# A change to a kernel

A Trainium2 kernel in raw Bass. Each change is traced through the code before it is run; then its result is given, and at the end why.

## The inputs

From the reference program:

~~~python
D_MODEL = 1024
BATCH = 1
SEQ = 256
DEPTH = 1
SSM_GROUP = 16
SSM_STATE = 64
SSM_WIDTH = D_MODEL // 2
SSM_GROUPS = SSM_WIDTH // SSM_GROUP
HEAD_DIM = 64
N_HEADS = D_MODEL // HEAD_DIM
N_KV = N_HEADS // 4
HPG = N_HEADS // N_KV
ATTN_WIDTH = N_HEADS * HEAD_DIM
KV_WIDTH = N_KV * HEAD_DIM
CMP_BLOCK = 32
CMP_STRIDE = 16
CMP_HIDDEN = 4 * HEAD_DIM
SLC_BLOCK = 64
SLC_TOPK = 16
WINDOW = 512
Q_CHUNK = 64
FORCED_SCORE = 1e4
IN_WIDTH = ATTN_WIDTH + 6 * KV_WIDTH + 3 * N_HEADS + SSM_WIDTH + 2 * D_MODEL
N_GROUPS = 4
EXP_PER_GROUP = 8
N_EXPERTS = N_GROUPS * EXP_PER_GROUP
TOPK_IN_GROUP = 2
D_EXPERT = D_MODEL // 4
MOE_BLOCK = 128
EPS = 1e-6
NEG = -1e30
GRID_W = 64
CTX_LEN = 256
NA_HEADS = 8
NA_WIN_R = 8
NA_WIN_C = 16
GQA_HEADS = 8
GQA_KV_HEADS = 2
Q_BLOCK = 128
ROPE_THETA = 10000.0
N_EXPERTS_2 = 32
TOP_K = 4
D_FF = D_MODEL
SWIGLU_LIMIT = 7.0
SWIGLU_ALPHA = 1.702
EXPERT_BLOCK = 128
NORM_EPS = 1e-6
NA_WIDTH = NA_HEADS * HEAD_DIM
IN_COLS = sum(IN_SPLITS)
def setup_inputs(seed=0):
    out = dict(first_inputs(seed))
    for name, value in second_inputs(seed + 1).items():
        if name != "x":
            out[name + "_2"] = value
    return out
def setup_inputs(seed=0):
    import zlib
    import numpy as np
    out = dict(_drawn_inputs(seed))
    spreads = {}
    factors = {'ada_b': 2.86,
     'norm1_g': 8.0,
     'ssm_lam_re': 8.0,
     'ssm_lam_im': 3.211,
     'ssm_log_dt': 3.302,
     'ssm_b_re': 4.525,
     'ssm_b_im': 6.224,
     'ssm_c_re': 5.281,
     'ssm_c_im': 4.282,
     'nsa_cmp_pos': 8.0,
     'norm2_g': 2.701,
     'moe_b_group': 8.0,
     'moe_b_expert': 7.041,
     'g_pre_mix_2': 2.766,
     'g_post_ffn_2': 4.008,
     'rpb_2': 4.691,
     'g_qnorm_2': 4.212,
     'g_knorm_2': 6.384,
     'b_router_2': 3.074,
     'b_gu_2': 8.0,
     'b_dn_2': 8.0}
    for name, (base, spread) in spreads.items():
        noise = np.random.default_rng([zlib.crc32(name.encode()), seed]).standard_normal(out[name].shape)
        drawn = base * np.exp(spread * noise) if base else spread * noise
        out[name] = __import__('jax').numpy.asarray(drawn.astype(out[name].dtype))
    for name, factor in factors.items():
        out[name] = (out[name] * factor).astype(out[name].dtype)
    return out
~~~

## The kernel

This version passes the check below. Parts that the changes do not touch are left out, as marked.

~~~python
from contextlib import ExitStack
import numpy as np
import concourse.bass as bass
from concourse import mybir
F32 = mybir.dt.float32
BF16 = mybir.dt.bfloat16
I32 = mybir.dt.int32
ALU = mybir.AluOpType
ACT = mybir.ActivationFunctionType
AX = mybir.AxisListType
P = 128
T = 256
D = 1024
KD = D // P
TT = T // P
HD = 64
NCMP = 15
EPS = 1e-6
NEG = -1e30
# ... lines 20 to 26 stand in the diff
SIN2PI = 6.283185
MAGIC = 1.5 * 2.0 ** 23
CONST = {}
def constants():
    p = np.arange(P)
    parts = {}
# ... lines 33 to 43 left out
    parts["time"] = np.broadcast_to(np.arange(T + 1)[None, :], (P, T + 1))
# ... lines 45 to 47 left out
    c0 = np.clip(col - 8, 0, 48)
    kc = np.arange(64)
    parts["namask"] = np.where((kc[None, :] >= c0[:, None]) & (kc[None, :] < c0[:, None] + 16), 0.0, NEG)
    nf = 16
    freqs = 10000.0 ** (-np.arange(nf) / nf)
    row, cl = t // 64, t % 64
# ... lines 54 to 59 left out
    at, cols = 0, []
    for name, a in parts.items():
        CONST[name] = (at, a.shape[1])
        at += a.shape[1]
# ... lines 64 to 66 left out
NCONST = CONST_ARRAY.shape[1]
# ... lines 68 to 73 left out
def tiles(I):
    dense = np.empty((len(DENSE), P, SLOT), np.float32)
    for i, (name, at, rows, n) in enumerate(DENSE):
        dense[i] = I[name][:, at:at + n].reshape(rows // P, P, n).transpose(1, 0, 2).reshape(P, SLOT)
    out = {"dense_dram": dense}
    for name in ("moe_w_gate", "moe_w_up", "moe_w_down"):
        a = I[name]
        out[f"in_{name}_dram"] = np.ascontiguousarray(a.reshape(E, -1, P, a.shape[2]).transpose(0, 2, 1, 3)).reshape(E, P, SLOT)
    return out
def packed(I):
# ... lines 84 to 87 left out
    for at, name in ((0, "ada_b"), (48, "norm1_g"), (56, "norm2_g"), (64, "final_g"), (72, "nsa_cmp_pos"), (104, "c"),
                     (112, "c_2"), (120, "c_ctx_2")):
        rows(0, at, name)
    for at, name in ((0, "b_mod_2"), (48, "g_pre_mix_2"), (56, "g_post_mix_2"), (64, "g_pre_ffn_2"), (72, "g_post_ffn_2")):
        rows(1, at, name)
    for at, name in ((0, "ssm_lam_re"), (16, "ssm_lam_im"), (48, "ssm_d")):
# ... lines 94 to 101 left out
    by_rows = lambda a: a.reshape(-1, P, a.shape[-1]).transpose(1, 0, 2)
# ... lines 103 to 109 left out
class Counts:
# ... lines 111 to 117 left out
    def nth(self, sem, key):
        return 1 if self.known is None else self.known[self.names[id(sem)], key]
def program(nc, A, const, ssm, tables, out, known):
    counts = Counts(known)
    mark, nth = counts.mark, counts.nth
    with ExitStack() as ctx:
        def sb(name, shape, dt=F32):
            return ctx.enter_context(nc.sbuf_tensor(name, shape, dt))
# ... lines 126 to 132 left out
        def cst(name, a=None, b=None):
            at, n = CONST[name]
            return K[:, at + (a or 0):at + (n if b is None else b)]
# ... lines 136 to 139 left out
        hN = sb("hN", [P, TT, D])
# ... lines 141 to 157 left out
        ps = ctx.enter_context(nc.psum_tensor("ps", [P, 8, 512], F32))
        def carve(at, *shape):
            n = int(np.prod(shape))
            assert at + n <= ARENA, (at, n)
            v = arena[:, at:at + n]
            if len(shape) == 2:
                v = v.rearrange("p (a b) -> p a b", b=shape[1])
            if len(shape) == 3:
                v = v.rearrange("p (a b c) -> p a b c", b=shape[1], c=shape[2])
            return v
        hflat = hT[:, :, :].rearrange("p a b -> p (a b)")
        xtok = hflat[:, 0:TT * D].rearrange("p (t h c) -> p t h c", h=2, c=512)
# ... lines 170 to 172 left out
        class Lay:
            def __init__(self, at=0):
                self.at = at
            def __call__(self, *shape):
                v = carve(self.at, *shape)
                self.at += int(np.prod(shape))
# ... lines 179 to 190 left out
        kcmp = hN[:, 0, :].rearrange("p (g t) -> p g t", t=T)
        vcmp = hN[:, 1, :].rearrange("p (g t) -> p g t", t=T)
# ... lines 193 to 219 left out
        mgd = hN[:, :, :].rearrange("p a b -> p (a b)").rearrange("p (k t) -> p k t", t=T)
# ... lines 221 to 237 left out
        qbN = L3(TT, 512)
        qt1 = L3(TT, 512)
        qt2 = L3(TT, 512)
        kbN = L3(4, P)
        kt1 = L3(4, P)
        M = Lay()
# ... lines 244 to 250 stand in the diff
        ysF, ysM = M(512), M(512)
        xsM1 = biasB[:, 0:1024].rearrange("p (k s) -> p k s", s=P)
        ysF1, ysM1 = biasB[:, 1024:2048], biasB[:, 2048:3072]
        glu = M(512)
        lin = M(512)
        sg = M(512)
        act = M(512)
        actT = M(4, P)
        esel16 = [M(SLOTS[2] // 2).bitcast(BF16), M(SLOTS[2] // 2).bitcast(BF16)]
        zero16 = M(256).bitcast(BF16)
        lg = M(TT, 36)
        le = M(TT, E)
        Am = M(TT, E)
        Wt = M(TT, E + 4)
        sel = M(TT, E + 8)
        t1 = M(E * E)
        t2 = M(E * E)
        gx = M(TT, 8)
        m8 = M(TT, 8)
        rt = M(TT, 16)
        crow = M(4, E)
# ... lines 272 to 275 left out
        def chunk(key, src, *shape):
            chunks.append((key, src, shape))
# ... lines 278 to 288 left out
        for i, (n, c, at) in enumerate(IN1):
# ... lines 290 to 302 left out
        chunk(("glu", 0), wcols("ssm_w_glu", 0, 512, 512), 4, 512)
# ... lines 304 to 315 left out
        for n, c, at in IN2:
# ... lines 317 to 331 left out
        def slot_ap(i, shape):
            v = ring[:, i % RING, 0:int(np.prod(shape))]
            return v.rearrange("p (a b) -> p a b", b=shape[1])
# ... lines 335 to 338 left out
        def load(sp, key, i, src, shape):
            if i >= RING:
                sp.wait_ge(freed, i - RING + 1)
            sp.dma_start(slot_ap(i, shape), src).then_inc(full[i % RING], 16)
# ... lines 343 to 358 left out
        S = {(n, kind): {x: sem(f"moe{n}_{kind}_{x}") for x in STEPS} for n in (1, 2) for kind in ("first", "more")}
        used2 = sem("moe2_rows_used")
        gates_used = sem("moe1_gate_weights_used")
        def run_experts(eng, n, further, first, begin=lambda *_: None):
# ... lines 363 to 374 left out
        def mm(*a, start, stop, **k):
            ins = nc.tensor.matmul(*a, start=start, stop=stop, **k)
            if pending[0] and start and not stop:
                ins.then_inc(freed, pending[0])
                pending[0] = 0
            return ins
        @block.sync
        def _(sp):
            sp.dma_start(K[:, :], const[:, :]).then_inc(const_in, 16)
            for i in range(n1):
                key, src, shape = chunks[i]
                load(sp, key, i, src, shape)
            def load_moe1(group, wait):
                for j in range(3 * GROUP[1]):
                    wait(j)
                    src = A["moe_w_" + ("gate", "up", "down")[j // 4]][bass.ds(group * 4 + j % 4, 1)].rearrange("e p c -> p (e c)")
                    i = moe1_at + j
                    sp.dma_start(ring[:, i % RING, :], src).then_inc(full[i % RING], 16)
            s1, s2 = S[1, "first"], S[2, "first"]
            def free1(j, groups):
                sp.wait_ge((gates_used, s1["hidden"], s1["down"])[j // 4], groups)
# ... lines 396 to 398 left out
            for i in range(n1, len(chunks)):
                key, src, shape = chunks[i]
# ... lines 401 to 406 left out
                sp.dma_start(slot_ap(at, shape), src).then_inc(full[at % RING], 16)
            def load_moe2(e, wait):
                for j in range(12):
                    i = moe2_at + j
                    wait(i, j)
                    if j < 8:
                        src = A["w_gu_2"][bass.ds(e, 1), j * P:(j + 1) * P, :].rearrange("e p c -> p (e c)")
                        sp.dma_start(ring[:, i % RING, :], src).then_inc(full[i % RING], 16)
                    else:
                        src = A["w_dn_2"][bass.ds(e, 1), (j - 8) * 256:(j - 7) * 256, :].rearrange("e (k p) c -> p (e k) c", p=P)
                        sp.dma_start(slot_ap(i, (2, D)), src).then_inc(full[i % RING], 16)
            def free2(e, j):
                if j == 7:
                    sp.wait_ge(s2["hidden"], e)
                elif j == 11:
                    sp.wait_ge(s2["down"], e)
# ... lines 423 to 433 left out
        def _(g):
            g.wait_ge(madeA, nth(madeA, "cols"))
            for kv in range(2):
                g.wait_ge(emptied, nth(emptied, ("p1", 6 + kv)))
                for c in range(16):
                    b = blocks[kv][c]
                    src = (kcmp, vcmp)[kv][:, :, 2 * c:2 * c + 16 * 14 + 1:16]
# ... lines 441 to 445 left out
            g.dma_start(hN[:, :, :], A["ctx_2"].rearrange("(a p) d -> p a d", p=P)).then_inc(ctx_in, 16)
            for tt in range(TT):
                if tt == 1:
                    g.wait_ge(filled, nth(filled, ("S", 2, 3)))
                for h in range(8):
                    for r in range(2):
                        row = 2 * tt + r
                        src = bass.AP(tensor=A["rpb_2"].tensor, offset=h * 465 + (7 - row) * 31 + 15 - 63,
                                      ap=[[1, 64], [31, 4], [1, 64]])
                        g.dma_start(nab2[64 * r:64 * r + 64, h, :].rearrange("p (a b) -> p a b", b=64), src).then_inc(bias_in[tt], 16)
# ... lines 456 to 459 left out
            g.wait_ge(madeA, nth(madeA, ("hN", 2)))
# ... lines 461 to 466 left out
        def _(pe):
# ... lines 468 to 721 left out
            def router_constant(n):
                wr, nr, rbias, sh = routers[n]
# ... lines 724 to 776 left out
            w = weights(pe, ("glu", 0))
# ... lines 778 to 819 left out
            def moe_front(n):
# ... lines 821 to 824 left out
                last.then_inc(filled, mark(filled, ("hN", n)))
# ... lines 826 to 833 left out
                for tt in range(TT):
                    mm(ps[:, 1, 128 + tt * E:128 + (tt + 1) * E], cst("before"), Am[:, tt, :], start=True, stop=tt == 0)
# ... lines 836 to 840 left out
                pe.wait_ge(madeA, nth(madeA, ("hN", n)))
                for b in ((4,) if n == 1 else (4, 5, 6)):
                    mm(ps[:, b, :], zero16[:, 0:P], zero16, start=True, stop=True)
            def gather_group(s, onehot):
                for k in range(KD):
                    for tt in range(TT):
                        last = mm(ps[:, 2 * (k // 4), (k % 4) * P:(k % 4 + 1) * P], hN[:, tt, k * P:(k + 1) * P], onehot[:, tt, :],
                                  start=tt == 0, stop=tt == 1)
                last.then_inc(s["gathered"], 1)
# ... lines 850 to 856 stand in the diff
                for k in range(4):
                    for tt in range(TT):
                        d = (4 * half + k) * P
                        last = mm(ps[:, 0, k * P:(k + 1) * P], hN[:, tt, d:d + P], onehot[:, tt, :], start=tt == 0, stop=tt == 1)
                last.then_inc(s["gathered"], 1)
            def spread_turn(s, onehot, bank, at):
# ... lines 863 to 865 left out
            def scatter_group(s, ys, onehotT):
                for k in range(KD):
                    last = mm(ps[:, 4 + k // 2, (k % 2) * T:(k % 2 + 1) * T], ys[:, k * P:(k + 1) * P], onehotT,
                              start=False, stop=False, skip_group_check=True)
                last.then_inc(s["scattered"], 1)
            def scatter(s, ys, onehotT):
                for tt in range(TT):
                    for h in range(2):
                        r = 64 * h
                        last = mm(ps[:, 4 + 2 * tt + h, :], onehotT[r:r + 64, tt * P:(tt + 1) * P], ys[r:r + 64, :],
# ... lines 876 to 882 stand in the diff
                i = moe1_at + 3 * GROUP[1] * u + j
                pe.wait_ge(full[i % RING], it * 32 + 16 * (i // RING + 1))
                return slot_ap(i, shape)
            def hidden_group(it, u, s, xs, first):
                for n in range(2):
                    w = [group_tile(it, u, 4 * n + x, (KD, 256)) for x in range(4)]
                    for k in range(KD):
                        for x in range(4):
                            last = mm(ps[32 * x:32 * x + 32, 1, n * 256:(n + 1) * 256], xs[:, k, x * 32:(x + 1) * 32],
                                      w[x][:, k, :], start=k == 0, stop=k == KD - 1)
                    if n == 0 and first:
                        last.then_inc(gates_used, 1)
                last.then_inc(s["hidden"], 1)
            def down_group(it, u, s):
                w = [group_tile(it, u, 8 + x, (2, D)) for x in range(4)]
                for half in range(2):
                    for f in range(2):
                        for x in range(4):
                            last = mm(ps[32 * x:32 * x + 32, 3 * half, :], actT[:, f, x * 32:(x + 1) * 32],
                                      w[x][:, f, half * 512:(half + 1) * 512], start=f == 0, stop=f == 1)
                last.then_inc(s["down"], 1)
            def rows2(e, j):
# ... lines 905 to 911 stand in the diff
                           start=True, stop=False)
                for k in range(KD):
                    w = rows2(e, k)
                    for n in range(2):
                        for r in range(2):
                            last = mm(ps[64 * r:64 * r + 64, 1 + n, :], xs[:, k, :], w[:, n, r * 512:(r + 1) * 512],
# ... lines 918 to 926 stand in the diff
                    w = rows2(e, 8 + f // 2)
# ... lines 928 to 935 stand in the diff
                def further(it, u, p, q, b):
                    pe.wait_ge(s["ys"], p + 1)
                    pe.wait_ge(x["gather_onehot"], q + 1)
                    gather_group(x, ohgM)
                    pe.wait_ge(x["xs"], q * 2 + 2)
                    hidden_group(it, u, x, xsM1, False)
# ... lines 942 to 948 stand in the diff
                    pe.wait_ge(x["ys"], q + 1)
                    scatter_group(x, ysM1, ohtM)
                def first(it, u, p):
                    hidden_group(it, u, s, xsP, True)
                    pe.wait_ge(s["gather_onehot"], p + 2)
                    pe.wait_ge(s["ys"], p + 1)
                    gather_group(s, ohgF)
# ... lines 956 to 962 stand in the diff
                    pe.wait_ge(s["xs"], p * 2 + 4)
                    down_group(it, u, s)
                def begin(it, u, p):
                    pe.wait_ge(s["xs"], p * 2 + 2)
                    pe.wait_ge(s["spread"], p + 1)
# ... lines 968 to 970 left out
                run_experts(pe, 1, further, first, begin)
                pe.wait_ge(s["ys"], E // GROUP[1] + 1)
                pe.wait_ge(s["spread"], E // GROUP[1] + 1)
                scatter_group(s, ysF1, ohtF[1])
            def moe2():
                s, x = S[2, "first"], S[2, "more"]
# ... lines 977 to 996 stand in the diff
                    pe.wait_ge(s["ys"], e + 1)
                    scatter(s, ysF, ohtF[(u + 1) % 2])
                    if u == 1:
# ... lines 1000 to 1009 stand in the diff
                    pe.wait_ge(s["spread_onehot"], e + 1)
                pe.wait_ge(s["gather_onehot"], 1)
                for half in range(2):
                    if half == 1:
                        pe.wait_ge(s["xs"], 1)
                    gather_half(s, ohgF, half)
                pe.wait_ge(madeV, nth(madeV, ("tables", 2)))
                run_experts(pe, 2, further, first, begin)
                pe.wait_ge(s["ys"], E + 1)
                pe.wait_ge(s["spread"], E + 1)
                scatter(s, ysF, ohtF[1])
# ... lines 1021 to 1027 left out
            for tt in range(TT):
                for k in range(KD):
                    last = transpose(ps[:, 1 + tt * 2 + k // 4, (k % 4) * P:(k % 4 + 1) * P], hN[:, tt, k * P:(k + 1) * P])
# ... lines 1031 to 1130 left out
            pe.wait_ge(madeV, nth(madeV, "bias16"))
# ... lines 1132 to 1135 left out
        def _(act_):
            a = nc.scalar.activation
            act_.dma_start(hN[:, :, :], A["x"].rearrange("(a p) d -> p a d", p=P)).then_inc(xin, 16)
# ... lines 1139 to 1142 left out
            def sqrt(key, dst):
                act_.wait_ge(madeV, nth(madeV, ("var", key)))
                a(dst, dst, ACT.Sqrt).then_inc(madeA, mark(madeA, ("std", key)))
            def square(key, src):
                a(hT[:, :, T:2 * T], src, ACT.Square).then_inc(madeA, mark(madeA, ("sq", key)))
            def four_banks(dst_of):
                for tt in range(TT):
                    for q in range(2):
                        src = ps[:, 1 + tt * 2 + q, :]
# ... lines 1152 to 1172 left out
            def mod_columns(g):
                act_.wait_ge(filled, nth(filled, ("mod columns", g)))
                src = ps[:, 2, :].rearrange("p (b m c) -> p m b c", m=4, c=32)
# ... lines 1176 to 1224 left out
            for i, (n, c, _) in enumerate(IN1):
                if n in ("u", "q"):
                    dst = (uT if n == "u" else qT)[:, 2 * c:2 * c + 2, :]
                    take(lambda b: copy(dst, two(b), 0.125 if n == "q" else 1.0))
                elif n in ("kslc", "kwin"):
                    dst = kslc if n == "kslc" else kwin
# ... lines 1231 to 1316 left out
            def gate_products(n):
                for i in range(gate_at[0], gate_at[0] + n):
                    if i % (2 * KD) == 2 * KD - 1:
# ... lines 1320 to 1322 left out
                        dst = mgd[:, 2 * c:2 * c + 2, :] if x == 0 else hT[:, 2 * c:2 * c + 2, T:2 * T]
                        copy(dst, ps[:, 7, :].rearrange("p (m t) -> p m t", t=T)).then_inc(emptied, mark(emptied, ("gate", group)))
# ... lines 1325 to 1340 left out
            def moe_front(n):
# ... lines 1342 to 1346 left out
                act_.wait_ge(filled, nth(filled, ("hN", n)))
                for j, bank in enumerate((0, 2, 3, 4)):
                    tt, q = j // 2, j % 2
                    last = a(hN[:, tt, q * 512:(q + 1) * 512], ps[:, bank, :], ACT.Identity, scale=rtok[:, tt:tt + 1])
# ... lines 1351 to 1354 left out
                last.then_inc(madeA, mark(madeA, ("hN", n)))
                act_.wait_ge(madeV, nth(madeV, ("shifted", n)))
                last = a(Wt[:, :, 0:E], le[:, :, :], ACT.Exp)
                if n == 1:
                    last = a(rt[:, :, 0:4], gx[:, :, 0:4], ACT.Exp)
                last.then_inc(madeA, mark(madeA, ("exp", n)))
# ... lines 1361 to 1367 stand in the diff
                        d = 4 * half + k
                        last = a(dst[:, d, :], ps[:, bank, k * P:(k + 1) * P], ACT.Identity, scale=gs[:, d:d + 1], bias=sh[:, d:d + 1])
                    last.then_inc(s["xs"], 1)
                def block_of(s, q, onehotT, second=None):
                    if second is not None:
                        act_.wait_ge(s["hidden"], q)
                        half_out(s, 0, xsP, 0)
# ... lines 1375 to 1380 stand in the diff
                        act_.wait_ge(s["gathered"], q + 1)
                        half_out(s, 1, xsP, 2)
                    act_.wait_ge(s["turned"], q)
                    copy(actT.rearrange("p a b -> p (a b)")[:, 0:w], ps[:, 3, 0:w]).then_inc(s["actT"], 1)
                    if second is not None:
                        act_.wait_ge(s["gathered"], second * 2 + 4)
                        half_out(s, 1, xsP, 0)
                    act_.wait_ge(s["spreadT"], q)
                    copy(onehotT, ps[:, 3, T:2 * T] if n == 1 else ps[:, 1, 0:T]).then_inc(s["spread"], 1)
                if n == 2:
                    for half in range(2):
                        act_.wait_ge(s["gathered"], half + 1)
                        half_out(s, half, xsP, 0)
                else:
                    act_.wait_ge(s["gathered"], 1)
                    half_out(s, 1, xsP, 2)
                act_.wait_ge(madeV, nth(madeV, ("tables", n)))
                run_experts(act_, n, lambda it, u, e, q, b: block_of(x, q + 1, ohtM),
# ... lines 1399 to 1471 left out
        def _(v):
            V = nc.vector
            tt_, ts, stt = V.tensor_tensor, V.tensor_scalar, V.scalar_tensor_tensor
            def B(x, n):
                return x[:, :, None].broadcast_to([P, x.shape[1], n])
            def over(x, n):
                return x[:, None, :].broadcast_to([P, n, x.shape[1]])
            def rms(key, bank, dst, n=D):
                v.wait_ge(filled, nth(filled, ("ss", key)))
                ts(dst, ps[:, bank, 0:T], 1.0 / n, EPS, ALU.mult, ALU.add).then_inc(madeV, mark(madeV, ("var", key)))
# ... lines 1482 to 1504 left out
            def step(ins):
                v.drain()
# ... lines 1507 to 1519 left out
            stt(gain[:, 0, :], mod1[:, 8:16], 1.0, cols[:, 0, 48:56], ALU.add, ALU.mult).then_inc(madeV, mark(madeV, "gain1"))
# ... lines 1521 to 1560 left out
            def fraction(j):
# ... lines 1562 to 1566 left out
                stt(f, cst("time", 0, T), th, f, ALU.mult, ALU.subtract).then_inc(madeV, mark(madeV, ("fr", j)))
# ... lines 1568 to 1605 left out
            def maxima(n, i, u):
# ... lines 1607 to 1610 left out
                dst = stat[:, i % 2, 0:ns].rearrange("p (a s) -> p a s", a=2)
                V.tensor_reduce(dst, sc[:, :, :, 0:m], AX.X, ALU.max, negate=True).then_inc(madeV, mark(madeV, ("mx", n, i)))
# ... lines 1613 to 1628 left out
            def bias(tt):
                v.wait_ge(bias_in[tt], 256)
                x = nab2[:, :, :].rearrange("p h (r c) -> p (h r) c", c=64)
                tt_(x, x, over(cst("namask"), 32), ALU.add).then_inc(madeV, mark(madeV, ("bias", tt)))
# ... lines 1633 to 1649 left out
            def router_constant(n):
                wr, nr, gs = routers[n]
# ... lines 1652 to 1655 left out
            def clear_tables(n):
                V.memset(zero16, 0.0)
                V.memset(sel[:, :, E:E + 8], 0.0)
                V.memset(Wt[:, :, E:E + 4], 0.0)
# ... lines 1660 to 1673 left out
            stt(gain[:, 1, :], mod1[:, 32:40], 1.0, cols[:, 0, 56:64], ALU.add, ALU.mult)
            stt(gain[:, 2, :], mod2[:, 8:16, 0], 1.0, cols[:, 1, 48:56], ALU.add, ALU.mult)
            stt(gain[:, 3, :], mod2[:, 8:16, 1], 1.0, cols[:, 1, 48:56], ALU.add, ALU.mult)
            tt_(gain[:, 4, :], mod2[:, 16:24, 0], cols[:, 1, 56:64], ALU.mult)
            stt(gain[:, 5, :], mod2[:, 32:40, 0], 1.0, cols[:, 1, 64:72], ALU.add, ALU.mult)
# ... lines 1679 to 1683 left out
            for c in range(4):
                v.wait_ge(filled, nth(filled, ("tm", c)))
                for m in range(2):
                    k = 2 * c + m
                    last = stt(xT[:, k, :], ps[:, 4 + c, m * T:(m + 1) * T], mod1[:, 16 + k:17 + k], xT[:, k, :], ALU.mult, ALU.add)
                last.then_inc(madeV, mark(madeV, ("xf", 1, c)))
            def each(x, n):
                return x[:, :, None].broadcast_to([P, x.shape[1], n])
            def top_groups():
# ... lines 1693 to 1697 left out
                step(tt_(y, other, mine, ALU.is_equal))
                flat = lambda x: x[:, 0:TT * 16].rearrange("p (t i) -> p t i", i=16)
                step(tt_(flat(t2), flat(t2), over(cst("earlier"), TT), ALU.mult))
                step(tt_(x, x, y, ALU.add))
                step(V.tensor_reduce(gx[:, :, 4:8], x, AX.X, ALU.add))
                step(ts(gx[:, :, 4:8], gx[:, :, 4:8], 0.5, NEG, ALU.is_ge, ALU.mult))
# ... lines 1704 to 1706 left out
            def top_experts(kth):
# ... lines 1708 to 1712 left out
                tt_(gt, le, each(m8[:, :, kth - 1], E), ALU.is_gt)
                step(tt_(eq, le, each(m8[:, :, kth - 1], E), ALU.is_equal))
                V.tensor_reduce(rt[:, :, 12], gt, AX.X, ALU.add)
                step(V.tensor_tensor_scan(cum, cst("restart"), t2[:, 0:TT * E], 0.0, ALU.mult, ALU.add))
                step(tt_(cum.rearrange("p (t e) -> p t e", e=E), cum.rearrange("p (t e) -> p t e", e=E), each(rt[:, :, 12], E), ALU.add))
                step(stt(t2[:, 0:TT * E], cum, kth + 0.5, t2[:, 0:TT * E], ALU.is_lt, ALU.mult))
                tt_(Am[:, :, :], gt, eq, ALU.add).then_inc(madeV, mark(madeV, ("chosen", 1 if kth == 2 else 2)))
            def moe_front(n):
                nr = routers[n][1]
                v.wait_ge(filled, nth(filled, ("router", n)))
                ts(stok[:, :], ps[:, 1, 128:128 + TT], 1.0 / D, EPS, ALU.mult, ALU.add).then_inc(madeV, mark(madeV, ("var", n)))
# ... lines 1724 to 1726 left out
                for tt in range(TT):
                    last = stt((lg if n == 1 else le)[:, tt, 0:nr], ps[:, 1, tt * 64:tt * 64 + nr], rtok[:, tt:tt + 1],
# ... lines 1729 to 1734 left out
                if n == 1:
                    tt_(gx[:, :, 0:4], gx[:, :, 0:4], each(rt[:, :, 8], 4), ALU.subtract)
                tt_(le[:, :, :], le[:, :, :], each(m8[:, :, 0], E), ALU.subtract).then_inc(madeV, mark(madeV, ("shifted", n)))
                v.drain()
                v.wait_ge(filled, nth(filled, ("places", n)))
                places = ps[:, 1, 128:128 + TT * E].rearrange("p (t e) -> p t e", e=E)
                step(stt(sel[:, :, 0:E], places, 1.0, Am[:, :, :], ALU.add, ALU.mult))
            def block_tables(n):
                N = E if n == 2 else E // 4
                cnt = ps[0:1, 1, 256:256 + E]
                c0, c1 = crow[0:1, 0, 0:N], crow[0:1, 1, 0:N]
# ... lines 1746 to 1752 stand in the diff
                step(tt_(c1, c1, c0, ALU.subtract))
                V.tensor_copy(tabI[0:1, 0, 0:N], c0)
                V.tensor_copy(tabI[0:1, 1, 0:N], c1).then_inc(madeV, mark(madeV, ("tables", n)))
            def shares(n):
                v.wait_ge(madeA, nth(madeA, ("exp", n)))
                step(tt_(Wt[:, :, 0:E], Wt[:, :, 0:E], Am[:, :, :], ALU.mult))
                V.tensor_reduce(rt[:, :, 10], Wt[:, :, 0:E], AX.X, ALU.add)
                if n == 1:
                    step(V.tensor_reduce(rt[:, :, 11], rt[:, :, 0:4], AX.X, ALU.add))
                    step(tt_(rt[:, :, 10], rt[:, :, 10], rt[:, :, 11], ALU.mult))
                v.drain()
                step(V.reciprocal(rt[:, :, 10], rt[:, :, 10]))
                step(tt_(Wt[:, :, 0:E], Wt[:, :, 0:E], each(rt[:, :, 10], E), ALU.mult))
# ... lines 1766 to 1772 stand in the diff
                    return table[:, :, bass.ds(g * 4, 4)][:, :, :, None].broadcast_to([P, TT, 4, SLOTS[1]])
                def gather_onehot(s, dst, g, slots, pair=1):
                    if n == 1:
                        last = tt_(dst.rearrange("p a (x s) -> p a x s", s=SLOTS[1]), of_slots(slots), of_group(sel, g), ALU.is_equal)
# ... lines 1777 to 1783 stand in the diff
                        d4 = dst.rearrange("p a (x s) -> p a x s", s=SLOTS[1])
                        step(tt_(d4, of_slots(slots), of_group(sel, g), ALU.is_equal))
# ... lines 1786 to 1801 stand in the diff
                    last.then_inc(s["xs"], 1)
                def ys_out(s, dst, dst1):
                    if n == 1:
                        V.tensor_copy(dst1[:, 0:512], ps[:, 0, :])
                        V.tensor_copy(dst1[:, 512:1024], ps[:, 3, :]).then_inc(s["ys"], 1)
                    else:
                        V.tensor_copy(dst, ps[:, 3, :]).then_inc(s["ys"], 1)
# ... lines 1809 to 1830 stand in the diff
                    pair_out(x, xsM1) if n == 1 else xs_out(x, xsM)
                    units(x, q + 1)
                    v.wait_ge(x["down"], q + 1)
                    ys_out(x, ysM, ysM1)
                def first(it, u, e):
                    units(s, e + 1)
                    if n == 1:
                        v.wait_ge(s["gathered"], e + 2)
                        pair_out(s, xsP)
                        gather_onehot(s, ohgF, e + 2, slots0)
                    else:
                        select(esel16[(u + 1) % 2], e + 1)
# ... lines 1843 to 1847 left out
                    v.wait_ge(s["down"], e + 1)
                    ys_out(s, ysF, ysF1)
                gather_onehot(s, ohgF, 0, slots0, 1 if n == 1 else 2)
                V.memset(rt[:, :, 13:14], 0.0).then_inc(s["ys"], 1)
                V.memset(crow[:, 3, 0:1], 0.0).then_inc(s["spread"], 1)
                block_tables(n)
                if n == 2:
                    select(esel16[0], 0)
                else:
                    v.wait_ge(s["gathered"], 1)
                    pair_out(s, xsP)
# ... lines 1859 to 1862 left out
                run_experts(v, n, further, first)
# ... lines 1864 to 1866 left out
            for k in range(KD):
                last = stt(xT[:, k, :], ps[:, 4 + k // 2, (k % 2) * T:(k % 2 + 1) * T], mod1[:, 40 + k:41 + k], xT[:, k, :], ALU.mult, ALU.add)
# ... lines 1869 to 1882 left out
            ts(rn[:, 0:24], rn[:, 0:24], 1.0 / HD, EPS, ALU.mult, ALU.add).then_inc(madeV, mark(madeV, ("var", "heads")))
# ... lines 1884 to 1890 left out
            for x, x1, x2, nh in ((qbN, qt1, qt2, 8), (kbN, kt1, qt2, 2)):
                for tt in range(TT):
                    h3 = lambda y: y[:, tt, 0:nh * HD].rearrange("p (h d) -> p h d", d=HD)
                    h5 = lambda y: y[:, tt, 0:nh * HD].rearrange("p (h a b c) -> p h a b c", a=2, b=2, c=16)
                    tt_(h3(x1), h3(x), over(cst("ropecos", tt * HD, (tt + 1) * HD), nh), ALU.mult)
                    sn = cst("ropesin", tt * HD, (tt + 1) * HD).rearrange("p (a b c) -> p a b c", a=2, b=2)
# ... lines 1897 to 1906 left out
            step(V.tensor_copy(bias16[0:96], bias32[0:96]))
            for r in (64, 32):
                step(tt_(bias32[0:r], bias32[0:r], bias16[0:r], ALU.subtract))
                last = V.tensor_copy(bias16[0:r], bias32[0:r])
                step(last)
            last.then_inc(madeV, mark(madeV, "bias16"))
# ... lines 1913 to 1932 left out
            ts(stok[:, :], stok[:, :], 1.0 / D, EPS, ALU.mult, ALU.add).then_inc(madeV, mark(madeV, ("var", "postf")))
# ... lines 1934 to 1948 left out
def kernel(**inputs):
# ... lines 1950 to 1961 left out
    for _ in range(2):
        nc = _bacc.Bacc("TRN2", target_bir_lowering=False, num_devices=1)
        A = {name[:-5].removeprefix("in_"): nc.dram_tensor(name, shape, F32, kind="ExternalInput").ap()
# ... lines 1965 to 1970 left out
~~~

## The check

Each version is built for the chip and then run in the instruction-level simulator with its race detector on. The run must end, and the outputs must be finite and agree with the reference within bounds. A version can fail by a data race, a semaphore race, a deadlock, NaN or inf, wrong values, a read of memory that it has not written, or a refusal by the build. The simulator fills memory that was never written with NaN and refuses most reads of bytes that still belong to an earlier tile.

## Change 1, to the kernel above

~~~diff
--- before.py
+++ after.py
@@ -20,7 +20,8 @@
 E = 32
 GROUP = {1: 4, 2: 1}
 SLOTS = {1: 32, 2: 64}
-MAXB = {n: T // SLOTS[n] for n in (1, 2)}
+MORE = 32
+MAXB = {n: 1 + (T - SLOTS[n]) // MORE for n in (1, 2)}
 RING = 12
 SLOT = 2048
 TWO_PI = 2 * np.pi
@@ -244,7 +245,7 @@
         biasB = M(3072)
         bias16 = biasB[:, 0:1536].bitcast(BF16)
         bias32 = carve(4608, 3072)
-        xsP, xsM = M(KD, P), M(KD, SLOTS[2])
+        xsP, xsM = M(KD, P), M(KD, MORE)
         ohgF, ohgM = M(TT, P), M(TT, P)
         ohsF, ohsM = M(TT, P), M(TT, P)
         ohtF, ohtM = [M(T), M(T)], M(T)
@@ -850,7 +851,7 @@
             def gather(s, xs_onehot):
                 for k in range(KD):
                     for tt in range(TT):
-                        last = mm(ps[:, 3, k * SLOTS[2]:(k + 1) * SLOTS[2]], hN[:, tt, k * P:(k + 1) * P], xs_onehot[:, tt, :],
+                        last = mm(ps[:, 3, k * MORE:(k + 1) * MORE], hN[:, tt, k * P:(k + 1) * P], xs_onehot[:, tt, :],
                                   start=tt == 0, stop=tt == 1)
                 last.then_inc(s["gathered"], 1)
             def gather_half(s, onehot, half):
@@ -876,7 +877,7 @@
                                   start=False, stop=False, skip_group_check=True)
                 last.then_inc(s["scattered"], 1)
             def act_turn(n, s):
-                for j in range(4 if n == 2 else 2):
+                for j in range(n):
                     last = transpose(ps[:, 3, j * P:(j + 1) * P], act[:, j * P:(j + 1) * P])
                 last.then_inc(s["turned"], 1)
             def group_tile(it, u, j, shape):
@@ -905,7 +906,7 @@
                 i = moe2_at + j
                 pe.wait_ge(full[i % RING], e * 16 + 16 * (i // RING + 1))
                 return slot_ap(i, (2, D))
-            def hidden2(e, u, s, xs, first):
+            def hidden2(e, u, s, xs):
                 for n in range(2):
                     for r in range(2):
                         mm(ps[64 * r:64 * r + 64, 1 + n, :], esel16[u][0:96], bias16[0:96, n * D + r * 512:n * D + (r + 1) * 512],
@@ -918,9 +919,9 @@
                                       start=False, stop=k == KD - 1)
                     if k == KD - 1:
                         last.then_inc(s["hidden"], 1)
-                    elif first:
+                    else:
                         last.then_inc(used2, 1)
-            def down2(e, u, s, first):
+            def down2(e, u, s):
                 for r in range(2):
                     mm(ps[64 * r:64 * r + 64, 3, :], esel16[u][0:96], bias16[0:96, 2048 + r * 512:2048 + (r + 1) * 512], start=True, stop=False)
                 for f in range(8):
@@ -928,8 +929,30 @@
                     for r in range(2):
                         last = mm(ps[64 * r:64 * r + 64, 3, :], actT[:, f % 4, (f // 4) * 64:(f // 4 + 1) * 64],
                                   w[:, f % 2, r * 512:(r + 1) * 512], start=False, stop=f == 7)
-                    if first and f % 2 == 1 and f < 7:
+                    if f % 2 == 1 and f < 7:
                         last.then_inc(used2, 1)
+                last.then_inc(s["down"], 1)
+            def hidden_strips(e, u, s, xs):
+                for n in range(2):
+                    for x in range(4):
+                        mm(ps[32 * x:32 * x + 32, 1 + n, 0:256], esel16[u][0:96, 0:MORE],
+                           bias16[0:96, n * D + x * 256:n * D + (x + 1) * 256], start=True, stop=False)
+                for k in range(KD):
+                    w = rows2(e, k)
+                    for n in range(2):
+                        for x in range(4):
+                            last = mm(ps[32 * x:32 * x + 32, 1 + n, 0:256], xs[:, k, :], w[:, n, x * 256:(x + 1) * 256],
+                                      start=False, stop=k == KD - 1)
+                last.then_inc(s["hidden"], 1)
+            def down_strips(e, u, s):
+                for h in range(2):
+                    mm(ps[64 * h:64 * h + 32, 3, :], esel16[u][0:96, 0:MORE], bias16[0:96, 2048 + h * 512:2560 + h * 512], start=True, stop=False)
+                for i in range(4):
+                    w = [rows2(e, 8 + (4 * part + i) // 2) for part in range(2)]
+                    for q in range(4):
+                        h, f = q // 2, 4 * (q % 2) + i
+                        last = mm(ps[32 * q:32 * q + 32, 3, :], actT[:, f % 2, (f // 2) * MORE:(f // 2 + 1) * MORE],
+                                  w[q % 2][:, f % 2, h * 512:(h + 1) * 512], start=f == 4, stop=i == 3)
                 last.then_inc(s["down"], 1)
             def moe1():
                 s, x = S[1, "first"], S[1, "more"]
@@ -942,7 +965,7 @@
                     pe.wait_ge(x["spread_onehot"], q + 1)
                     spread_turn(x, ohsM, 3, T)
                     pe.wait_ge(x["act"], q + 1)
-                    act_turn(1, x)
+                    act_turn(2, x)
                     pe.wait_ge(x["actT"], q + 1)
                     pe.wait_ge(x["spread"], q + 1)
                     down_group(it, u, x)
@@ -956,7 +979,7 @@
                     pe.wait_ge(s["spread_onehot"], p + 1)
                     spread_turn(s, ohsF, 3, T)
                     pe.wait_ge(s["act"], p + 1)
-                    act_turn(1, s)
+                    act_turn(2, s)
                     scatter_group(s, ysF1, ohtF[(u + 1) % 2])
                     pe.wait_ge(s["actT"], p + 1)
                     pe.wait_ge(s["spread"], p + 2)
@@ -977,20 +1000,20 @@
                 def further(it, u, e, q, b):
                     pe.wait_ge(s["ys"], e + 1)
                     pe.wait_ge(x["gather_onehot"], q + 1)
-                    gather(x, ohgM[:, :, 0:SLOTS[2]])
+                    gather(x, ohgM[:, :, 0:MORE])
                     pe.wait_ge(x["xs"], q + 1)
-                    hidden2(e, u, x, xsM, False)
+                    hidden_strips(e, u, x, xsM)
                     pe.wait_ge(x["act"], q + 1)
                     act_turn(2, x)
                     pe.wait_ge(x["spread_onehot"], q + 1)
                     spread_turn(x, ohsM, 1, 0)
                     pe.wait_ge(x["actT"], q + 1)
-                    down2(e, u, x, False)
+                    down_strips(e, u, x)
                     pe.wait_ge(x["ys"], q + 1)
                     pe.wait_ge(x["spread"], q + 1)
                     scatter(x, ysM, ohtM)
                 def first(it, u, e):
-                    hidden2(e, u, s, xsP[:, :, u * SLOTS[2]:(u + 1) * SLOTS[2]], True)
+                    hidden2(e, u, s, xsP[:, :, u * SLOTS[2]:(u + 1) * SLOTS[2]])
                     if u == 0:
                         pe.wait_ge(s["gather_onehot"], it + 2)
                         gather_half(s, ohgF, 0)
@@ -1000,10 +1023,10 @@
                         pe.wait_ge(s["xs"], it * 2 + 3)
                         gather_half(s, ohgF, 1)
                     pe.wait_ge(s["act"], e + 1)
-                    act_turn(2, s)
+                    act_turn(4, s)
                     spread_turn(s, ohsF, 1, 0)
                     pe.wait_ge(s["actT"], e + 1)
-                    down2(e, u, s, True)
+                    down2(e, u, s)
                 def begin(it, u, e):
                     pe.wait_ge(s["xs"], it * 2 + 2)
                     pe.wait_ge(s["spread"], e + 1)
@@ -1361,7 +1384,6 @@
             scales = {1: (gain[:, 1, :], mod1[:, 24:32]), 2: (gain[:, 5, :], mod2[:, 24:32, 0])}
             def moe(n):
                 s, x = S[n, "first"], S[n, "more"]
-                w = 512 if n == 2 else 256
                 gs, sh = scales[n]
                 def half_out(s, half, dst, bank):
                     for k in range(4):
@@ -1375,6 +1397,7 @@
                     if n == 1 and s is x:
                         act_.wait_ge(s["gathered"], q)
                         half_out(s, 1, xsM1, 2)
+                    w = 512 if n == 2 and s is not x else 256
                     act_.wait_ge(s["glu"], q)
                     a(sg[:, 0:w], glu[:, 0:w], ACT.Sigmoid, scale=1.702 if n == 2 else 1.0).then_inc(s["sig"], 1)
                     if n == 1 and s is not x:
@@ -1746,7 +1769,7 @@
                 if n == 1:
                     step(V.tensor_reduce(c1, cnt.rearrange("o (p x) -> o p x", x=4), AX.X, ALU.max))
                     cnt = c1
-                step(ts(c0, cnt, 1.0 / SLOTS[n], -(SLOTS[n] + 1.0) / (2 * SLOTS[n]), ALU.mult, ALU.add))
+                step(ts(c0, cnt, 1.0 / MORE, (-SLOTS[n] - 0.5) / MORE + 0.5, ALU.mult, ALU.add))
                 step(ts(c0, c0, MAGIC, None, ALU.add))
                 step(ts(c0, c0, -MAGIC, 0.0, ALU.add, ALU.max))
                 step(V.tensor_tensor_scan(c1, cst("ones", 0, N)[0:1], c0, 0.0, ALU.mult, ALU.add))
@@ -1766,7 +1789,6 @@
             scales = {1: (gain[:, 1, :], mod1[:, 24:32]), 2: (gain[:, 5, :], mod2[:, 24:32, 0])}
             def moe(n):
                 s, x = S[n, "first"], S[n, "more"]
-                w = 512 if n == 2 else 256
                 def of_slots(slots):
                     return slots[:, None, None, :].broadcast_to([P, TT, 4, SLOTS[1]])
                 def of_group(table, g):
@@ -1777,7 +1799,8 @@
                     else:
                         for x in range(pair):
                             for tt in range(TT):
-                                last = ts(dst[:, tt, x * SLOTS[2]:(x + 1) * SLOTS[2]], slots, sel[:, tt, bass.ds(g + x, 1)], None, ALU.is_equal)
+                                m = slots.shape[1]
+                                last = ts(dst[:, tt, x * m:(x + 1) * m], slots, sel[:, tt, bass.ds(g + x, 1)], None, ALU.is_equal)
                     last.then_inc(s["gather_onehot"], 1)
                 def spread_onehot(s, dst, g, slots):
                     if n == 1:
@@ -1786,16 +1809,17 @@
                         last = tt_(d4, d4, of_group(Wt, g), ALU.mult)
                     else:
                         for tt in range(TT):
-                            for x in range(2):
+                            m = slots.shape[1]
+                            for x in range(P // m):
                                 e = bass.ds(g, 1)
-                                last = ts(dst[:, tt, x * SLOTS[2]:(x + 1) * SLOTS[2]], slots, sel[:, tt, e], Wt[:, tt, e],
+                                last = ts(dst[:, tt, x * m:(x + 1) * m], slots, sel[:, tt, e], Wt[:, tt, e],
                                           ALU.is_equal, ALU.mult)
                     last.then_inc(s["spread_onehot"], 1)
                 gs, sh = scales[n]
                 def xs_out(s, dst):
-                    for k in range(KD):
-                        last = ts(dst[:, k, :], ps[:, 3, k * SLOTS[2]:(k + 1) * SLOTS[2]], gs[:, k:k + 1], sh[:, k:k + 1], ALU.mult, ALU.add)
-                    last.then_inc(s["xs"], 1)
+                    src = ps[:, 3, 0:KD * MORE].rearrange("p (k s) -> p k s", s=MORE)
+                    step(tt_(dst, src, each(gs, MORE), ALU.mult))
+                    tt_(dst, dst, each(sh, MORE), ALU.add).then_inc(s["xs"], 1)
                 def pair_out(s, dst):
                     for k in range(4):
                         last = ts(dst[:, k, :], ps[:, 0, k * P:(k + 1) * P], gs[:, k:k + 1], sh[:, k:k + 1], ALU.mult, ALU.add)
@@ -1809,22 +1833,23 @@
                 def select(dst, e):
                     V.tensor_copy(dst[0:96], cst("third")[0:96, bass.ds(e, 1)].broadcast_to([96, SLOTS[2]]))
                 def units(s, q):
+                    w = 512 if n == 2 and s is not x else 256
                     v.wait_ge(s["hidden"], q)
                     if n == 1:
                         V.tensor_copy(glu[:, 0:w], ps[:, 1, 0:w]).then_inc(s["glu"], 1)
                         v.drain()
                         tt_(lin[:, 0:w], ps[:, 1, w:2 * w], glu[:, 0:w], ALU.mult)
                     else:
-                        ts(glu, ps[:, 1, :], 7.0, None, ALU.min).then_inc(s["glu"], 1)
-                        ts(lin, ps[:, 2, :], 7.0, -7.0, ALU.min, ALU.max)
+                        ts(glu[:, 0:w], ps[:, 1, 0:w], 7.0, None, ALU.min).then_inc(s["glu"], 1)
+                        ts(lin[:, 0:w], ps[:, 2, 0:w], 7.0, -7.0, ALU.min, ALU.max)
                         v.drain()
-                        stt(lin, lin, 1.0, glu, ALU.add, ALU.mult)
+                        stt(lin[:, 0:w], lin[:, 0:w], 1.0, glu[:, 0:w], ALU.add, ALU.mult)
                     v.drain()
                     v.wait_ge(s["sig"], q)
                     tt_(act[:, 0:w], lin[:, 0:w], sg[:, 0:w], ALU.mult).then_inc(s["act"], 1)
                 slots0 = cst("time", 1, SLOTS[n] + 1)
                 def further(it, u, e, q, b):
-                    slots = cst("time", 1)[:, bass.ds(b * SLOTS[n], SLOTS[n])]
+                    slots = cst("time", 1)[:, bass.ds(b * MORE + (SLOTS[n] - MORE), MORE)]
                     gather_onehot(x, ohgM, e, slots)
                     spread_onehot(x, ohsM, e, slots)
                     v.wait_ge(x["gathered"], q + 1)
~~~

### Trace

1. The hunks in order.
- `MORE = 32`; `MAXB` becomes 8 for n=1 and 7 for n=2.
- `xsM` shrinks from (8, 64) to (8, 32), so every later `M` buffer moves down 256 columns.
- `gather` writes 32-column pieces of bank 3.
- `act_turn(n, s)` now takes the number of transposes.
- `hidden2` and `down2` lose `first`.
- `hidden_strips` (banks 1, 2) and `down_strips` (bank 3) are new.
- Calls in `moe1` and `moe2` follow.
- ACT's `w` moves into `block_of`, DVE's into `units`.
- `block_tables` gets a new rounding constant.
- Both one-hot builders take their width from `slots`.
- `xs_out` becomes two tensor_tensor operations.
- `further` slices `time` at `b * MORE + (SLOTS[n] - MORE)`.

2. Block counts. n=2: c0 = round((cnt − 64.5)/32 + 0.5). cnt 64 gives 0.484, so 0; 65 gives 0.516, so 1; 96 gives 1.484, so 1; 97 gives 1.516, so 2; 256 gives 6.484, so 6. That is ceil((cnt−64)/32). n=1: the offset is −32.5/32 + 0.5 = −0.515625, equal to the old −33/64. Small counts are clamped by `ALU.max` with 0.

3. Does the dynamic slice stay in range? `cst("time", 1)` has 256 columns. With the first further block numbered 1, n=2 starts at 64, giving slots 65 to 96, directly after `slots0` (1 to 64). The last, b=6, starts at 224 and ends at 256. For n=1 the added term is 0, and b=7 ends at 256. The loop over b is in left-out lines; the old form `b * SLOTS[n]` only made sense with b from 1 to MAXB−1, and the new one fits that same range.

4. Layout. `M` starts at 0: `biasB` 0–3072, `xsP` 3072–4096, `xsM` now 4096–4352, `ohgF` to 4608, `ohgM` to 4864, `ohsF` to 5120, `ohsM` to 5376, `ohtF` to 5888, `ohtM` to 6144, `ysF` to 6656, `ysM` to 7168, `glu` to 7680, `lin` to 8192. `bias32 = carve(4608, 3072)` spans 4608–7680. Before, it ran from `ohgF` into half of `glu`; now from `ohgM` through all of `glu`. Could it hit something live? In the printed lines, the `M` buffers that it covers are written only inside `moe`, and the split into `bias16` is earlier in DVE order than the printed `moe` code for n=2 appears to run. The front's tables (`lg`, `le`, `Am`, `Wt`, `sel`, `t1`) and `zero16` lie above 9216. Collisions of the shifted tables with other layouts depend on lines left out; the call site of `clear_tables` is not visible.

5. One-hots. For a further block m = 32: `ohgM[:, tt, 0:32]` is written, and PE reads exactly `ohgM[:, :, 0:MORE]`. `spread_onehot` runs x over 128//32 = 4 copies, filling all 128 columns of `ohsM`. First blocks have m = 64, with `pair` 2 and two copies, as before. The loop variable `x` is local to each builder, so it does not change the `x` that `units` compares with.

6. `gather` and `xs_out`. PE writes 8 × 32 = 256 columns of bank 3. `src` reads [128, 8, 32]; `each(gs, MORE)` is [128, 8, 32] and `each` is defined earlier in the same engine's function. Only one input is in PSUM, as the Trainium skill's PSUM page requires for VectorE; the second operation has both inputs in SBUF, both starting at partition 0. Is the in-place second operation a stale read? The Trainium skill's VectorE page says same-engine order alone does not protect a read after write; `step` issues `v.drain()` between the two operations. The `xs` increment is on the second operation, after the bank read, and `pe.wait_ge(x["xs"], q + 1)` precedes PE's next bank 3 write.

7. `hidden_strips`. For x = 0, 1, 3 the output is at partitions 0, 32, 96, columns 0:256. Bias: lhsT [96, 32], rhs [96, 256] at `n*D + x*256`; `select` broadcasts one value over 64 columns, so 0:32 suffices. Weight `w[:, n, x*256:...]` matches. Each (bank, quadrant) holds one group, opened by its bias matmul; the Trainium skill's PSUM page makes clearing per bank × quadrant, so interleaving four is safe. All 128 rows × 256 columns are written, exactly what `units` reads with w = 256.

8. Activation and transpose. `act[32x+s, c]` holds feature 256x + c. `act_turn(2, x)` puts feature 256x + 128j + c at `actT[c, j, 32x+s]`, so with f = 2x + j the operand is `actT[:, f % 2, (f // 2) * MORE:...]`, which is what `down_strips` uses. f=5 gives j=1, x=2: columns 64:96. ACT copies 256 columns in the block where `s is x`; first blocks keep w = 512 and `act_turn(4, s)`; n=1 gets 2 transposes and 256. `w` is assigned before its uses in both functions.

9. `down_strips`. i=0: q=0 f=0, start false, onto the bias in rows 0–31; q=1 f=4, start true, rows 32–63; q=2 f=0, rows 64–95 onto bias at `64*h`, h=1; q=3 f=4, start true. i=3: f = 3 and 7, stop. `w[q % 2]` is tile 8 + (4·part + i)//2 = 8 + f//2, with inner index f % 2. So rows 0–31 hold bias plus half the sum, rows 32–63 the other half. Is the split ever added up? `scatter` contracts `onehotT[r:r+64]` with `ys[r:r+64]`, and the one-hot repeats every 32 rows, so both halves land on the same token. The bias enters once per half h.

10. Counts and order. `used2`: `hidden2` gives 7 and `down2` 3 per expert, as `first=True` did; the strips give none, as `first=False` did. `hidden`, `down`, `turned` and `xs` still rise once per block.
Bank 1: `spread_turn(x, ohsM, 1, 0)` follows the `act` wait, which follows both reads by `units`. ACT's copy out of bank 1 is awaited by `x["spread"]` before `scatter`, hence before the next block's strips. The earlier first block's copy is covered by `begin`'s `pe.wait_ge(s["spread"], e + 1)`.
Bank 3: `x["ys"]` is awaited before the next `gather`.
`ohsM`: DVE rewrites it after `v.wait_ge(x["down"], q + 1)`, which follows the spread transposes in PE's program order; the TensorE page states matmuls complete in that order. `ysM` is rewritten only after the next `down`, which follows its `scatter`.

11. Do the new matmuls disturb `pending`? The bias matmuls are start and not stop, as in `hidden2` before, so the same kind of instruction would carry it; the f = 4 starts come later and find it 0.

12. Weighing. Counts, slots, strip indices, bank order and semaphores all close. The riskiest new access is the split accumulation in bank 3 read by `ys_out`; it closes with the four-fold `spread_onehot` and the 64-row contraction in `scatter`. What remains is the 256-column shift against layouts not printed. The forecast is a pass.

Verdict before the run: it passes the check (chance of passing: 84 in 100).

### Result

The version passed the check.

## Why change 1 passed

A near version failed with a data race:

~~~text
PsumBankConflict: PSUM bank conflict (core 0): PE WRITE(ps) and the earlier PE WRITE(ps) both use PSUM bank 4, partitions 0-31, and nothing orders them: the earlier instruction is PE instruction #3495 and engine PE is only synchronized with PE instructions through #3494. PSUM collision: two Tensor Engine matmuls from different row tiles (stationary operands at SBUF partitions 0 and 32, tiling mode 32x128) write the same PSUM bank quadrant (partitions 0-127 and 0-127) without ordering. The PE array runs different row tiles of one tiling mode concurrently; on trn2 this is NRT error 1004 (PSUM_COLLISION) at 4 or more fp32 columns per matmul and silently wrong sums at 1-2 columns.
[cut]
~~~

From that version to this one (the hunks that bear on the fault; one other is left out):

~~~diff
--- before.py
+++ after.py
@@ -946,20 +946,13 @@
                 last.then_inc(s["hidden"], 1)
             def down_strips(e, u, s):
-                for q in range(4):
-                    mm(ps[32 * q:32 * q + 32, 3, 0:256], esel16[u][0:96, 0:MORE],
-                       bias16[0:96, 2048 + q * 256:2304 + q * 256], start=True, stop=False)
-                for f in range(8):
-                    w = rows2(e, 8 + f // 2)
+                for h in range(2):
+                    mm(ps[64 * h:64 * h + 32, 3, :], esel16[u][0:96, 0:MORE], bias16[0:96, 2048 + h * 512:2560 + h * 512], start=True, stop=False)
+                for i in range(4):
+                    w = [rows2(e, 8 + (4 * part + i) // 2) for part in range(2)]
                     for q in range(4):
-                        last = mm(ps[32 * q:32 * q + 32, 3, 0:256], actT[:, f % 2, (f // 2) * MORE:(f // 2 + 1) * MORE],
-                                  w[:, f % 2, q * 256:(q + 1) * 256], start=False, stop=f == 7)
+                        h, f = q // 2, 4 * (q % 2) + i
+                        last = mm(ps[32 * q:32 * q + 32, 3, :], actT[:, f % 2, (f // 2) * MORE:(f // 2 + 1) * MORE],
+                                  w[q % 2][:, f % 2, h * 512:(h + 1) * 512], start=f == 4, stop=i == 3)
                 last.then_inc(s["down"], 1)
-            def scatter_strips(s, ys, onehotT):
-                for tt in range(TT):
-                    for q in range(4):
-                        r = 32 * q
-                        last = mm(ps[:, 4 + 2 * tt + q // 2, (q % 2) * 256:(q % 2 + 1) * 256], onehotT[r:r + 32, tt * P:(tt + 1) * P],
-                                  ys[r:r + 32, 0:256], start=False, stop=False, skip_group_check=True)
-                last.then_inc(s["scattered"], 1)
             def moe1():
                 s, x = S[1, "first"], S[1, "more"]
@@ -1019,5 +1012,5 @@
                     pe.wait_ge(x["ys"], q + 1)
                     pe.wait_ge(x["spread"], q + 1)
-                    scatter_strips(x, ysM, ohtM)
+                    scatter(x, ysM, ohtM)
                 def first(it, u, e):
                     hidden2(e, u, s, xsP[:, :, u * SLOTS[2]:(u + 1) * SLOTS[2]])
~~~

The easiest place to break it was the scatter of a further block in banks 4 to 7. The near version's `scatter_strips` contracted `onehotT[r:r + 32, ...]` with `r = 32 * q` and wrote bank `4 + 2 * tt + q // 2`. With tt=0, q=0 and q=1 both write bank 4, over all 128 partitions, from stationary operands at partitions 0 and 32. The message names those start partitions and that bank, so the pair is q=0 and q=1. Their column halves differ, but that does not help.

The deciding rule is on the skill page on PSUM, and the message repeats it: different row tiles must not write one bank at the same time, and software must order them. Program order on PE does not.

This version calls `scatter(x, ysM, ohtM)`. There `r = 64 * h` and the bank is `4 + 2 * tt + h`, so row tile 0 writes only banks 4 and 6, and row tile 64 only banks 5 and 7. `down_strips` was rebuilt to feed it: each 64-row half of `ysM` holds two 32-row partial sums over 512 columns. `spread_onehot` repeats its slots four times (`range(P // m)`), so the 64-row contraction adds them, and the bias enters once per half.

The trace in hindsight. The forecast was right. Step 9 decided the values: it followed the two 32-row partial sums into the 64-row contraction. Step 10's count of `xs` as once per block does not hold for n=1, where it rises twice (`q * 2 + 2`). No step tested which row tile writes which of banks 4 to 7; steps 9 and 12 credit the 64-row contraction with the sum only, not with keeping two row tiles out of one bank. Step 3 rests on the left-out loop over b, step 4 on left-out layouts, and step 10's order of `begin`, `further` and `first` on the left-out `run_experts`. Step 11's claim that `pending` is already 0 follows from the printed `mm`: the two bias matmuls of `down_strips`, start and not stop, take any pending count before the f = 4 starts, and `rows2` sets none. The result settles the doubts over b and the 256-column shift for the simulator; a chip was not run.

To carry over. When a matmul's contraction is cut into strips of fewer than 128 partitions, list for each strip the row tile (the stationary operand's start partition) and the PSUM bank, and check that no bank quadrant is written by two row tiles of one tiling mode with nothing ordering them, even at disjoint columns.
